# A change to a kernel

A Trainium2 kernel in raw Bass. Each change is traced through the code before it is run; then its result is given, and at the end why.

## The inputs

From the reference program:

~~~python
D_MODEL = 1024
BATCH = 1
SEQ = 2048
DEPTH = 1
DEC_BATCH = 8
DEC_SEQ = 8
PAST_LEN = 16384
PAGE_SIZE = 128
PLE_DIM = 256
MIX_WIDTH = D_MODEL
POOL_WIDTH = MIX_WIDTH // 2
POOL_WINDOWS = (2, 4, 8, 16)
POOL_GROUPS = len(POOL_WINDOWS)
POOL_GROUP_DIM = POOL_WIDTH // POOL_GROUPS
POOL_BUF = max(POOL_WINDOWS) - 1
GLA_VDIM = MIX_WIDTH - POOL_WIDTH
GLA_HEADS = 4
GLA_HEAD_V = GLA_VDIM // GLA_HEADS
GLA_KDIM = GLA_VDIM // 2
GLA_HEAD_K = GLA_KDIM // GLA_HEADS
GLA_GATE_RANK = 16
GLA_GATE_NORMALIZER = 16.0
GLA_CHUNK = 64
D_FF = 2816
CONV_W = 3
CONV_BUF = CONV_W - 1
EPS = 1e-6
SPLIT_IDX = (
    POOL_WIDTH,
    POOL_WIDTH + GLA_KDIM,
    POOL_WIDTH + 2 * GLA_KDIM,
    POOL_WIDTH + 2 * GLA_KDIM + GLA_VDIM,
    POOL_WIDTH + 2 * GLA_KDIM + GLA_VDIM + GLA_GATE_RANK,
)
IN_PROJ_DIM = SPLIT_IDX[-1] + GLA_VDIM
kernel_name = "pool_gla_hybrid_decode_step"
_drawn_inputs = setup_inputs
def setup_inputs(seed: int = 0) -> dict:
    key = jax.random.key(seed)
    ks = list(jax.random.split(key, 32))
    ctr = [0]
    def nrm(shape, scale):
        kk = ks[ctr[0]]
        ctr[0] += 1
        return jax.random.normal(kk, shape, jnp.float32) * scale
    def gain(shape):
        return 1.0 + nrm(shape, 0.02)
    Ld = (DEPTH,)
    return {
        "x_prompt": nrm((BATCH, SEQ, D_MODEL), 1.0),
        "x_sample": nrm((DEC_BATCH, DEC_SEQ, D_MODEL), 1.0),
        "state_pool": nrm(Ld + (DEC_BATCH, POOL_BUF, POOL_WIDTH), 1.0),
        "state_gla": nrm(Ld + (DEC_BATCH, GLA_HEADS, GLA_HEAD_K, GLA_HEAD_V), 1.0),
        "state_conv": nrm(Ld + (DEC_BATCH, CONV_BUF, D_FF), 1.0),
        "p_prompt": nrm(Ld + (BATCH, SEQ, PLE_DIM), 1.0),
        "p_sample": nrm(Ld + (DEC_BATCH, DEC_SEQ, PLE_DIM), 1.0),
        "g_pre_mix": gain(Ld + (D_MODEL,)),
        "w_in": nrm(Ld + (D_MODEL, IN_PROJ_DIM), D_MODEL ** -0.5),
        "w_gk2": nrm(Ld + (GLA_GATE_RANK, GLA_KDIM), GLA_GATE_RANK ** -0.5),
        "b_gk2": nrm(Ld + (GLA_KDIM,), 0.02),
        "w_pool": nrm(Ld + (POOL_GROUPS, POOL_GROUP_DIM, POOL_GROUP_DIM), POOL_GROUP_DIM ** -0.5),
        "pool_scale": gain(Ld + (POOL_WIDTH,)),
        "gla_norm": gain(Ld + (GLA_HEAD_V,)),
        "w_o": nrm(Ld + (MIX_WIDTH, D_MODEL), MIX_WIDTH ** -0.5),
        "g_post_mix": gain(Ld + (D_MODEL,)),
        "g_pre_ffn": gain(Ld + (D_MODEL,)),
        "w_up": nrm(Ld + (D_MODEL, 2 * D_FF), D_MODEL ** -0.5),
        "w_conv": nrm(Ld + (CONV_W, D_FF), CONV_W ** -0.5),
        "b_conv": nrm(Ld + (D_FF,), 0.02),
        "w_down": nrm(Ld + (D_FF, D_MODEL), D_FF ** -0.5),
        "g_post_ffn": gain(Ld + (D_MODEL,)),
        "w_ple": nrm(Ld + (PLE_DIM, D_MODEL), PLE_DIM ** -0.5),
        "w_ple_gate": nrm(Ld + (D_MODEL, D_MODEL), D_MODEL ** -0.5),
    }
def setup_inputs(seed=0):
    import zlib
    import numpy as np
    out = dict(_drawn_inputs(seed))
    spreads = {}
    factors = {'b_gk2': 6.265,
     'pool_scale': 4.401,
     'gla_norm': 6.177,
     'g_post_mix': 3.602,
     'g_pre_ffn': 2.809,
     'b_conv': 5.246,
     'g_post_ffn': 4.94}
    for name, (base, spread) in spreads.items():
        noise = np.random.default_rng([zlib.crc32(name.encode()), seed]).standard_normal(out[name].shape)
        drawn = base * np.exp(spread * noise) if base else spread * noise
        out[name] = __import__('jax').numpy.asarray(drawn.astype(out[name].dtype))
    for name, factor in factors.items():
        out[name] = (out[name] * factor).astype(out[name].dtype)
    return out
~~~

## The kernel

This version passes the check below. Parts that the changes do not touch are left out, as marked.

~~~python
from contextlib import ExitStack
import concourse.bass as bass
from concourse import mybir
F32 = mybir.dt.float32
F32R = mybir.dt.float32r
U8 = mybir.dt.uint8
ALU = mybir.AluOpType
ACT = mybir.ActivationFunctionType
P = 128
D = 1024
KD = D // P
SEQ, NSEQ, SLEN = 2048, 8, 8
TILES = 4
TOK = SEQ // TILES
HP = TOK // 2
HALF = HP + SLEN
T = 2 * HALF
NG = 4
POOLW, POOLG, HIST = 512, 4, 15
WINDOWS = (2, 4, 8, 16)
HEADS, KDIM, VDIM = 4, 64, 128
RANK = 16
FF = 2816
NF = FF // P
PLE = 256
EPS = 1e-6
LN_EXP = "natural_log_exp_and_others"
GATE_NORM = 16.0
ZS = 16 + TOK
ZW = ZS + 2 * 24
LEVELS = (64, 32, 16, 8, 4, 2, 1)
W_IN_COLS = ([768, 896] + [512, 640] + [1024 + P * j for j in range(4)] + [P * j for j in range(4)]
             + [1552 + P * j for j in range(4)])
GLOW_COL = 1536
U_IN, U_O, U_UP, U_DOWN, U_PLE, U_GATE, UNITS = 0, 16, 24, 68, 92, 94, 102
DOWN_PARTS = ((0, 8), (8, 7), (15, 7))
TICKS = 108
OUTS = 92
O_IN, O_O, O_UP, O_DOWN, O_PLE, O_GATE = 0, 16, 24, 68, 76, 84
def tick_of(unit):
    if unit < U_PLE:
        return unit
    if unit < U_GATE:
        return U_PLE + 4 * (unit - U_PLE) + 3
    return unit + 6
class Steps:
    def __init__(self, sem, names):
        self.sem, self.names, self.next = sem, list(names), 0
        assert len(set(self.names)) == len(self.names)
    def did(self, instruction, name):
        assert self.names[self.next] == name, (self.names[self.next], name)
        self.next += 1
        instruction.then_inc(self.sem, 1)
    def at(self, i, name):
        return (i + 1) * len(self.names) + self.names.index(name) + 1
    def before(self, i, name):
        return i * len(self.names) + self.names.index(name) + 1
def staggered(*kinds, n=KD):
    return [f"{kind}{s - d}" for s in range(n + len(kinds) - 1) for d, kind in enumerate(kinds)
            if 0 <= s - d < n]
PE_STEPS = (
# ... lines 62 to 68 left out
ACT_STEPS = (
# ... lines 70 to 79 left out
VEC_STEPS = (
    staggered("h", "h_lo")
    + ["gk_min", "gk", "cumsum0", "cumsum1", "states", "qk", "gap64", "operand64",
       "gap32", "scores_diag", "scores_small_diag", "scores64", "operand32",
       "gap16", "scores32", "operand16", "gap8", "scores16", "operand8", "gap4", "scores8", "operand4",
       "gap2", "scores4", "small4", "operand2", "gap1", "scores2", "small2", "operand1",
       "kd_gap", "scores1", "small1", "kd", "qb", "state0", "edges_scaled", "u_early",
       "u0", "u1", "u2", "u3", "state1", "u_lo0", "u_lo1", "state2", "state3", "mix_lo0", "u_lo2",
       "mix_lo1", "u_lo3", "state_small", "mix_lo2", "out_scaled0", "out_gated0", "mix_lo3",
       "out_scaled1", "out_gated1", "mix_lo4", "out_scaled2", "out_gated2", "mix_lo5",
       "out_scaled3", "out_gated3", "mix_lo6", "mix_lo7", "zeros_mix"]
    + staggered("mixed", "x_mixed") + staggered("f", "f_lo")
    + ["p_lo01", "p_lo23", "p_lo_small", "zeros_ffn"] + staggered("ffn", "x_ffn", "x_lo")
)
POOL_STEPS = ["window2", "window4", "window8", "window16", "z_tail", "z_history", "z_edges"]
CONSTANTS = 14
BUILT = 3 + 4 * len(LEVELS) + 7 + 1 + 4 + (1 + 3 + 7 + 15) + 3 + 2
HEAD_BANKS = (0, 0, 1, 0)
LAG = 3
CHAIN = 8
SQUARES = 32
def hybrid_layer(nc, x_prompt, x_sample, state_pool, state_gla, state_conv, p_prompt, p_sample,
                 g_pre_mix, w_in, w_gk2, b_gk2, w_pool, pool_scale, gla_norm, w_o, g_post_mix,
                 g_pre_ffn, w_up, w_conv, b_conv, w_down, g_post_ffn, w_ple, w_ple_gate,
                 y_prompt, y_sample, pool_prompt, gla_prompt, conv_prompt, pool_sample, gla_sample,
                 conv_sample):
    ctx = ExitStack()
    with ctx:
        base = [nc.sbuf_base + 31 & ~31]
        top = nc.sbuf_usable_end
        def at(name, shape, dtype, offset):
            return nc.alloc_sbuf_tensor_at(name, shape, dtype, offset=offset)
        def own(name, shape, dtype=F32):
            n = mybir.dt.size(dtype)
            for s in shape[1:]:
                n *= s
            o = base[0]
            base[0] = (o + n + 31) // 32 * 32
            assert base[0] <= top, (name, base[0], top)
            return at(name, shape, dtype, o)
        def region(words):
            o = base[0]
            base[0] += 4 * words
            assert base[0] <= top, (base[0], top)
            return o
        def placed(start, name, shape, dtype, cursor):
            n = 1
            for s in shape[1:]:
                n *= s
            t = at(name, shape, dtype, start + 4 * cursor[0])
            cursor[0] += (n + 7) // 8 * 8
            return t
# ... lines 132 to 152 left out
        S = own("S", [P, 2, P])
# ... lines 154 to 174 left out
        A = placed(scratch, "A", [P, 16, P], F32, c)
# ... lines 176 to 187 left out
        p_hi = at("p_hi", [P, 2, T], F32R, scratch + 4 * 1600)
        big = region(2 * NF * T)
        y_hi = at("y_hi", [P, NF, T], F32R, big)
        y_lo = at("y_lo", [P, NF, T], F32R, big + 4 * NF * T)
        c = [0]
        kT = placed(big, "kT", [P, 2, T], F32, c)
        qT = placed(big, "qT", [P, 2, T], F32, c)
        vT = placed(big, "vT", [P, HEADS, T], F32, c)
        ogT = placed(big, "ogT", [P, HEADS, T], F32, c)
        Z = placed(big, "Z", [P, POOLG, ZW], F32, c)
        win_a = placed(big, "win_a", [P, POOLG, ZW], F32, c)
        win_b = placed(big, "win_b", [P, POOLG, ZW], F32, c)
        u_hi = placed(big, "u_hi", [P, 2, T], F32R, c)
        u_lo = placed(big, "u_lo", [P, 2, T], F32R, c)
        cum = placed(big, "cum", [P, 2, T], F32, c)
        gap = placed(big, "gap", [P, 2, T], F32, c)
        opnd = [placed(big, f"opnd{n}", [P, 2, T], F32, c) for n in range(2)]
        v_tok = placed(big, "v_tok", [P, NG, HEADS * P], F32, c)
        v_small = placed(big, "v_small", [SLEN, 2, HEADS * P], F32, c)
        assert c[0] <= 2 * NF * T, c
        outT = at("outT", [P, HEADS, T], F32, big + 4 * 2 * (2 * T))
        out_sq = at("out_sq", [P, HEADS, T], F32, big + 4 * (6 * 2 * T + 2 * POOLG * ZW // 2))
        mixed = at("mixed", [P, KD, T], F32, big)
        c = [0]
        x_tok = placed(big, "x_tok", [P, NG, D], F32, c)
        x_small = placed(big, "x_small", [SLEN, 2, D], F32, c)
        y_tok = placed(big, "y_tok", [P, NG, D], F32, c)
        y_small = placed(big, "y_small", [SLEN, 2, D], F32, c)
        ple = placed(big, "ple", [P, KD, T], F32, c)
        sig = placed(big, "sig", [P, 2, T], F32, c)
        z_state_tok = placed(big, "z_state_tok", [2 * HIST * POOLG, P], F32, c)
        g_state_tok = placed(big, "g_state_tok", [4 * NF, P], F32, c)
        assert c[0] <= 2 * NF * T, c
        x_next = at("x_next", [P, KD, T], F32, big + 4 * (2 * NF * T - KD * T))
        assert c[0] <= 2 * NF * T - KD * T
        raw_at = big + 4 * (NG * D + 2 * D)
        raw_pool = at("raw_pool", [P, POOLG, P], F32, raw_at)
        raw_glow = at("raw_glow", [P, KD, RANK], F32, raw_at + 4 * 512)
        G = [ctx.enter_context(nc.psum_tensor(f"G{n}", [P, 2, 512], F32)) for n in range(2)]
        X = [ctx.enter_context(nc.psum_tensor(f"X{n}", [P, 2, 512], F32)) for n in range(2)]
        def halves(ps):
            return ps[:, :, 0:HALF]
        def split2(ap):
            return ap.rearrange("p (a c) -> p a c", a=2)
        def group_cols(c):
            return HALF * (c // 2) + P * (c % 2)
        def sem(name):
            return ctx.enter_context(nc.semaphore(name))
# ... lines 236 to 252 left out
        pe_s, act_s, vec_s, pool_s = sem("pe_steps"), sem("act_steps"), sem("vec_steps"), sem("pool_steps")
        pe_, act_, vec_, pool_ = (Steps(pe_s, PE_STEPS), Steps(act_s, ACT_STEPS),
                                  Steps(vec_s, VEC_STEPS), Steps(pool_s, POOL_STEPS))
        x_turned, x_moved = sem("x_turned"), sem("x_moved")
# ... lines 257 to 260 left out
        def tick(i, n):
            return i * TICKS + (n + 3)
        def evac(i, o):
            return evacuated[o % 2], i * (OUTS // 2) + (o // 2 + 2)
        def level_view(t, h, side=None):
            w = HALF if h <= 4 else HP
            v = t[:, :, :].rearrange("p d (a c) -> p (d a) c", a=2)[:, :, 0:w]
            v = v.rearrange("p s (n w) -> p s n w", w=2 * h)
            return v if side is None else v[:, :, :, h * side:h * side + h]
        block = ctx.enter_context(nc.Block())
        @block.sync
        def _(sp):
            def rows(w, first, n, col):
                return w[first:first + P * n, col].rearrange("(k p) c -> p k c", p=P)
            def load_unit(i, n, src, parts=KD):
                sp.wait_ge(lo_made, i * UNITS + (n + 1))
                sp.sem_inc(passed, 1)
                sp.dma_start(stage[n_mod(n)][:, 0:parts, :], src).then_inc(staged[n_mod(n)], 16)
            def n_mod(n):
                return n % 2 if isinstance(n, int) else n_parity[0]
            n_parity = [0]
            def load_x(tile, groups, small):
                for g in groups:
                    xp = x_prompt[0, bass.ds(tile * TOK + g * P, P), :]
                    sp.dma_start(x_tok[:, g, :], xp).then_inc(x_loaded, 16)
                if small:
                    xs = x_sample.rearrange("b s d -> s b d")[:, bass.ds(tile * 2, 2), :]
                    sp.dma_start(x_small[:, :, :], xs).then_inc(x_loaded, 16)
                    zs = state_pool[0].rearrange("b t (g c) -> (b t g) c", g=POOLG)
                    sp.dma_start(z_state_tok[:, :], zs[bass.ds(tile * 120, 120), :]).then_inc(states_loaded, 16)
                    gs = state_conv[0].rearrange("b t (f c) -> (b t f) c", f=NF)
                    sp.dma_start(g_state_tok[:, :], gs[bass.ds(tile * 88, 88), :]).then_inc(states_loaded, 16)
            load_x(0, range(NG), True)
            n = [0]
            def constant(dst, src):
                sp.dma_start(dst, src).then_inc(constants_loaded, 16)
                n[0] += 16
# ... lines 298 to 383 left out
        def _(pool):
            n = [0]
            def build(instruction):
                n[0] += 1
                instruction.then_inc(built, 1)
                pool.wait_ge(built, n[0])
# ... lines 390 to 393 left out
            sel = rms
            for n_level, h in enumerate(LEVELS):
                m = sel[:, 0:64].rearrange("p (n h) -> p n h", h=h)
                build(pool.memset(sel[:, 0:64], 1.0))
# ... lines 398 to 403 left out
            for a in range(2):
                for first in (0, P, HP):
                    build(pool.memset(keep[:, a * HALF + first:a * HALF + first + 1], 0.0))
            build(pool.memset(eps[:, :], EPS))
            for g, w in enumerate(WINDOWS):
                build(pool.memset(edge[:, g, :], 1.0 / w))
                for t in range(w - 1):
                    build(pool.memset(edge[:, g, t:t + 1], 1.0 / (t + 1)))
            build(pool.memset(z_past[:, :, :], 0.0))
            build(pool.memset(g_past[:, :, :], 0.0))
            build(pool.memset(S[:, :, :], 0.0))
            for w in (w_glow_hi, w_glow_lo):
                build(pool.memset(w[:, P:2 * P].bitcast(F32), 0.0))
            assert n[0] == BUILT, n
            with pool.Fori(0, TILES) as i:
                pool.wait_ge(y_turned, i * KD + 2)
                pool.sem_inc(passed, 1)
                pool.wait_ge(squared, i * SQUARES + KD)
                pool.sem_inc(passed, 1)
                pool.tensor_copy(xT[:, :, :], x_next[:, :, :]).then_inc(x_moved, 1)
                for o in (O_IN + 11, O_IN + 10):
                    pool.wait_ge(*evac(i, o))
                pool.wait_ge(vec_s, vec_.at(i, "states"))
                src, dst = Z, win_a
                for k, w in enumerate(WINDOWS):
                    if k:
                        pool.wait_ge(pool_s, pool_.at(i, f"window{WINDOWS[k - 1]}"))
                    pool_.did(pool.tensor_tensor(dst[:, k:, w - 1:], src[:, k:, w - 1:],
                                                 src[:, k:, w // 2 - 1:ZW - w // 2], ALU.add), f"window{w}")
                    src, dst = dst, (win_b if dst is win_a else win_a)
                tail = Z[:, :, ZS:].rearrange("p g (s t) -> p s t g", s=2)[:, :, 24 - HIST:, :]
                pool_.did(pool.tensor_copy(z_state[:, :].rearrange("p (s t g) -> p s t g", s=2, g=POOLG), tail),
                          "z_tail")
                pool_.did(pool.tensor_copy(z_past[:, :, 1:16], Z[:, :, ZS - HIST:ZS]), "z_history")
                pool.wait_ge(vec_s, vec_.at(i, "u_early"))
                pool.sem_inc(passed, 1)
                for g, w in enumerate(WINDOWS):
                    last = pool.memset(edge[:, g, :], 1.0 / w)
                pool_.did(last, "z_edges")
                pool.wait_ge(pe_s, pe_.at(i, "state_small"))
                pool.sem_inc(passed, 1)
                with pool.Fori(0, NF) as f:
# ... lines 446 to 455 left out
                    pool.tensor_copy(g_tail[:, :, :, bass.ds(f, 1)].rearrange("p s t o -> p s (t o)"),
                                     gx[:, :, 266:268]).then_inc(past_mid, 1)
            pool.wait_ge(pool_s, pool_.at(TILES - 1, "z_edges"))
            pool.tensor_copy(z_state[:, 0:60].rearrange("p (t g) -> p t g", g=POOLG),
                             z_past[:, :, 1:16].rearrange("p g t -> p t g")).then_inc(last_packed, 1)
        @block.scalar
        def _(act):
            def mod2(n):
                return n % 2 if isinstance(n, int) else parity[0]
            parity = [0]
            def split(i, n, free, parts=KD):
                s = mod2(n)
                act.wait_ge(staged[s], i * (UNITS // 2 * 16) + stage_count(n))
                act.wait_ge(ticks, tick(i, free))
                act.activation(w_hi[s][:, 0:parts, :], stage[s][:, 0:parts, :], ACT.Copy).then_inc(hi_made, 1)
            def stage_count(n):
                return (n // 2 + 1) * 16 if isinstance(n, int) else half_count[0]
            half_count = [0]
            def root(x, i, n, out=None, width=D):
                out = rms[:, :] if out is None else out
                act.activation(split2(out), halves(x), ACT.Ln, scale=1.0 / width, bias=eps[:, 0:1]).then_inc(logs, 1)
                act.wait_ge(logs, i * CHAIN + (n + 2))
                return act.activation(out, out, ACT.Exp, scale=-0.5)
            def square(src, i, n):
                act.wait_ge(summed, i * SQUARES + (n + 1))
                dst = squares[:, n % 2 if isinstance(n, int) else parity[0], :]
                act.activation(dst if len(src.shape) == 2 else split2(dst), src, ACT.Square).then_inc(squared, 1)
            act.wait_ge(credited, 1)
            def take_x(i, k, number=None):
                act.wait_ge(x_turned, i * KD + (k + 1))
                x = X[(k + 1) % 2 if isinstance(k, int) else 1 - parity[0]]
                block_ = x_next[:, k, :] if isinstance(k, int) else \
                    x_next[:, bass.ds(k, 1), :].rearrange("p o c -> p (o c)")
                act.activation(split2(block_), halves(x), ACT.Copy)
                act.wait_ge(summed, i * SQUARES + (k + 1))
                act.activation(split2(squares[:, k % 2 if isinstance(k, int) else parity[0], :]), halves(x),
                               ACT.Square).then_inc(squared, 1)
# ... lines 493 to 504 left out
            with act.Fori(0, TILES) as i:
# ... lines 506 to 516 left out
                def extras(s):
# ... lines 518 to 536 left out
                    if 4 <= s <= 10:
                        h = LEVELS[s - 4]
                        act.wait_ge(vec_s, vec_.at(i, f"gap{h}"))
                        v = level_view(gap, h)
                        act.activation(v[:, :, :, 0:h], v[:, :, :, 0:h], ACT.Exp, scale=-1.0 / GATE_NORM)
# ... lines 542 to 565 left out
                def copy_out(c):
                    act.wait_ge(pe_s, pe_.at(i, f"out{c}"))
                    act_.did(act.activation(outT[:, :, group_cols(c):group_cols(c) + P]
                                            .rearrange("p (d b) c -> p b d c", b=2),
                                            X[(c + 1) % 2][:, :, 0:2 * P].rearrange("p b (d c) -> p b d c", c=P),
                                            ACT.Copy), f"out{c}")
                def u_split(g):
                    act.wait_ge(vec_s, vec_.at(i, f"u{g}"))
                    if g >= 2:
                        act.wait_ge(pe_s, pe_.at(i, f"pool{g - 2}"))
                    w = win_a if g % 2 == 0 else win_b
                    act.activation(u_hi[:, g % 2, :].rearrange("p (a c) -> p a c", a=2)[:, :, 0:HP],
                                   w[:, g, 16:ZS].rearrange("p (a c) -> p a c", a=2), ACT.Copy)
                    act_.did(act.activation(u_hi[:, g % 2, :].rearrange("p (a c) -> p a c", a=2)[:, :, HP:],
                                            w[:, g, ZS:].rearrange("p (a c) -> p a c", a=2)[:, :, 16:], ACT.Copy),
                             f"u_hi{g}")
                def pool_split(g):
                    act.wait_ge(pe_s, pe_.at(i, f"pool{g}"))
                    act_.did(act.activation(split2(h_hi[:, g, :]), halves(X[1]), ACT.Copy,
                                            scale=scale_pool[:, g:g + 1]), f"mix_hi{g}")
                for m in range(16):
# ... lines 587 to 590 left out
                    if 8 <= m < 12:
                        g = m - 8
                        act.activation(Z[:, g, 16:ZS].rearrange("p (a c) -> p a c", a=2), src[:, :, 0:HP], ACT.Copy)
                        act.activation(Z[:, g, ZS:].rearrange("p (a c) -> p a c", a=2)[:, :, 16:],
                                       src[:, :, HP:], ACT.Copy).then_inc(evacuated[m % 2], 1)
                    else:
                        dst, at_, scale = ((kT, m, 1.0) if m < 2 else (qT, m - 2, KDIM ** -0.5) if m < 4
# ... lines 598 to 619 left out
                def head_split(h):
                    act.wait_ge(vec_s, vec_.at(i, f"out_gated{h}"))
                    act_.did(act.activation(h_hi[:, 4 + h, :], outT[:, h, :], ACT.Copy), f"mix_hi{4 + h}")
# ... lines 623 to 655 left out
                def ffn_block(f, last=False):
# ... lines 657 to 660 left out
                    act.activation(gx[:, :, 2:258], G[0][:, :, 0:HP], ACT.Copy)
                    act.activation(gx[:, :, 260:268], G[0][:, :, HP:HALF], ACT.Copy).then_inc(gate_copied, 1)
                    act.wait_ge(gate_copied, i * NF + f + 1)
                    act.wait_ge(past_in, i * NF + f + 1)
# ... lines 665 to 680 left out
                def down(j, r):
                    n, parts = U_DOWN + r + 1, DOWN_PARTS[(r + 1) % 3][1]
                    parity[0], half_count[0] = n % 2, j * 48 + (n // 2 + 1) * 16
                    split(i, j * 6 + n, j * 6 + (U_DOWN + r - 1), parts)
                    if r % 3 == 2:
                        act.wait_ge(ticks, tick(i, j * 6 + (U_DOWN + r)))
                        parity[0] = r // 3
                        square(halves(G[r // 3]), i, j * 2 + (24 + r // 3))
                        act.activation(split2(ffn_out[:, bass.ds(j * 2 + r // 3, 1), :].rearrange("p o c -> p (o c)")),
                                       halves(G[r // 3]), ACT.Copy).then_inc(evacuated[r // 3], 1)
                def p_split(x, cols, name):
                    act.wait_ge(pe_s, pe_.at(i, f"p_turned{name}"))
                    for b in range(2):
                        last = act.activation(p_hi[:, :, cols[b]:cols[b] + P],
                                              X[x][:, b, 0:256].rearrange("p (k c) -> p k c", k=2), ACT.Copy)
                    act_.did(last, f"p_hi{name}")
# ... lines 697 to 708 left out
                def copy_ple(m):
                    act.wait_ge(ticks, tick(i, U_PLE + m))
                    act.activation(split2(ple[:, m, :]), halves(G[m % 2]), ACT.Copy).then_inc(evacuated[m % 2], 1)
                def x_split(m):
                    act.wait_ge(vec_s, vec_.at(i, f"x_ffn{m}"))
                    act_.did(act.activation(h_hi[:, m, :], xT[:, m, :], ACT.Copy), f"x_hi{m}")
# ... lines 715 to 731 left out
                def gate(j, r):
                    act.wait_ge(ticks, tick(i, j * 2 + (tick_of(U_GATE) + r)))
                    act.wait_ge(y_turned, i * KD + j * 2 + (r + 1))
                    act.activation(split2(sig[:, r % 2, :]), halves(G[r % 2]), ACT.Sigmoid)\
                       .then_inc(evacuated[r % 2], 1)
                def copy_y(j, r):
                    act.wait_ge(y_turned, i * KD + j * 2 + (r + 3))
                    cols = bass.ds(j * (2 * P) + r * P, P)
                    act.activation(y_tok[:, :, cols], X[r % 2][:, 0, :].rearrange("p (g c) -> p g c", c=P), ACT.Copy)
                    act.activation(y_small[:, :, cols], X[r % 2][0:SLEN, 1, 0:2 * P].rearrange("p (a c) -> p a c", a=2),
                                   ACT.Copy).then_inc(y_copied, 1)
# ... lines 743 to 748 left out
                def gate_step(j, r):
                    n = U_GATE + r + 1
                    parity[0], half_count[0] = n % 2, j * 16 + (n // 2 + 1) * 16
                    split(i, j * 2 + n, j * 2 + (tick_of(U_GATE) + r - 1))
                    gate(j, r)
# ... lines 754 to 774 left out
        def _(dve):
            par = [0]
            def slot(n):
                return n % 2 if isinstance(n, int) else par[0]
            def exact(t):
                return t.bitcast(F32)
            def split(i, n, parts=KD):
                s = slot(n)
                dve.wait_ge(hi_made, i * UNITS + (n + 1))
                dve.tensor_tensor(w_lo[s][:, 0:parts, :], stage[s][:, 0:parts, :], exact(w_hi[s][:, 0:parts, :]),
                                  ALU.subtract).then_inc(lo_made, 1)
            def step(instruction, name):
                vec_.did(instruction, name)
            def own(i, name):
                dve.wait_ge(vec_s, vec_.at(i, name))
            def add_square(i, n):
                dve.wait_ge(squared, i * SQUARES + (n + 1))
                dve.wait_ge(summed, i * SQUARES + (n + 2))
                dve.tensor_tensor(total[:, :], total[:, :], squares[:, slot(n), :], ALU.add).then_inc(summed, 1)
            def sum_x(i, n, k=None):
                if k == 0:
                    dve.wait_ge(squared, i * SQUARES + 1)
                    dve.tensor_copy(total[:, :], squares[:, 0, :]).then_inc(summed, 1)
                else:
                    add_square(i, n)
# ... lines 800 to 816 left out
            with dve.Fori(0, TILES) as i:
                def scaled(m, x, gain, name, before, ready=None):
                    if m >= 2:
                        dve.wait_ge(act_s, act_.at(i, f"{before}_hi{m - 2}"))
                        own(i, f"{before}_lo{m - 2}")
                    elif ready:
                        dve.wait_ge(act_s, act_.at(i, ready))
                    step(dve.scalar_tensor_tensor(normed[:, m % 2, :], x[:, m, :], gains[:, gain, m:m + 1],
                                                  rms[:, :], ALU.mult, ALU.mult), name)
                def rest(m, name, hi_name, own_name):
                    dve.wait_ge(act_s, act_.at(i, hi_name))
                    own(i, own_name)
                    step(dve.tensor_tensor(h_lo[:, m, :], normed[:, m % 2, :], exact(h_hi[:, m, :]),
                                           ALU.subtract), name)
# ... lines 831 to 836 left out
                        rest(s - 1, f"h_lo{s - 1}", f"h_hi{s - 1}", f"h{s - 1}")
                def gap_step(h):
                    v = level_view(cum, h)
                    mid = v[:, :, :, h - 1:h].broadcast_to(list(v.shape))
                    step(dve.tensor_tensor(level_view(gap, h), v, mid, ALU.subtract), f"gap{h}")
                def operand_step(h, n):
                    dve.wait_ge(act_s, act_.at(i, f"decay{h}"))
                    if n >= 2:
                        dve.wait_ge(pe_s, pe_.at(i, f"scores{4 * h}" if 4 * h > 4 else f"small{4 * h}"))
                    elif n == 1:
                        dve.wait_ge(pe_s, pe_.at(i, "diag"))
                    dve.tensor_tensor(level_view(opnd[n % 2], h, 0), level_view(kT, h, 0), level_view(gap, h, 0), ALU.mult)
                    step(dve.tensor_tensor(level_view(opnd[n % 2], h, 1), level_view(qT, h, 1), level_view(gap, h, 1),
                                           ALU.mult), f"operand{h}")
                def take_scores(h, x, before):
                    dve.wait_ge(pe_s, pe_.at(i, f"scores{h}"))
                    own(i, before)
                    dve.sem_inc(passed, 1)
                    nb = 64 // h
                    out = A[:, :, :].rearrange("p r (n w) -> p r n w", w=2 * h)[:, :, :, h:]
                    mask = masks[:, LEVELS.index(h), :].rearrange("p (o n h) -> p o n h", o=1, h=h)
                    data = X[x][:, :, :].rearrange("p b (r n h) -> p (b r) n h", n=nb, h=h)
                    step(dve.copy_predicated(out, mask.broadcast_to([P, 16, nb, h]), data), f"scores{h}")
                def take_small(h, x, before):
                    dve.wait_ge(pe_s, pe_.at(i, f"small{h}"))
                    own(i, before)
                    dve.sem_inc(passed, 1)
                    nb = SLEN // 2 // h
                    for b in range(2):
                        out = A_s[:, 4 * b:4 * b + 4, :].rearrange("p r (n w) -> p r n w", w=2 * h)[:, :, :, h:]
                        mask = masks[0:SLEN, LEVELS.index(h), 0:SLEN // 2].rearrange("p (o n h) -> p o n h", o=1, h=h)
                        data = X[x][0:SLEN, b, 0:16].rearrange("p (r n h) -> p r n h", n=nb, h=h)
                        last = dve.copy_predicated(out, mask.broadcast_to([SLEN, 4, nb, h]), data)
                    step(last, f"small{h}")
                def update_state(c):
                    dve.wait_ge(act_s, act_.at(i, f"out{c}"))
                    if c:
                        own(i, f"state{c - 1}")
                    col = group_cols(c) + P - 1
                    for d in range(2):
                        for b in range(2):
                            r = slice(64 * b, 64 * b + 64)
                            last = dve.scalar_tensor_tensor(
                                S[r, d, :], S[r, d, :], cum[r, d, col:col + 1],
                                X[(c + 1) % 2][r, d, 256 + P * b:256 + P * b + P], ALU.mult, ALU.add)
                    step(last, f"state{c}")
                def extras(s):
                    if s == 1:
# ... lines 885 to 893 left out
                        for d in range(2):
                            step(dve.tensor_tensor_scan(cum[:, d, :], keep[:, :], gap[:, d, :], 0.0, ALU.mult, ALU.add),
                                 f"cumsum{d}")
                    if s == 2:
                        dve.wait_ge(stored_y, i * 32 + 32)
                        dve.wait_ge(act_s, act_.at(i, "pool_history"))
                        dve.wait_ge(pool_s, pool_.before(i, "z_history"))
                        dve.memset(Z[:, :, 0:1], 0.0)
                        dve.memset(Z[:, :, ZS:].rearrange("p g (s t) -> p g s t", s=2)[:, :, :, 0:1], 0.0)
                        dve.tensor_copy(Z[:, :, 1:16], z_past[:, :, 1:16])
                        for q in range(2):
                            last = dve.tensor_copy(Z[:, :, ZS + 24 * q + 1:ZS + 24 * q + 16],
                                                   z_in[:, 60 * q:60 * q + 60].rearrange("p (t g) -> p g t", g=POOLG))
                        step(last, "states")
                    if s == 4:
                        dve.wait_ge(x_moved, i + 1)
                        for o in (2, 3):
                            dve.wait_ge(*evac(i, o))
                        own(i, "cumsum1")
                        step(dve.tensor_tensor(opnd[1][:, :, :], qT[:, :, :], kT[:, :, :], ALU.mult), "qk")
                        gap_step(64)
                        operand_step(64, 0)
                    if s == 5:
                        own(i, "operand64")
                        gap_step(32)
                        dve.wait_ge(pe_s, pe_.at(i, "diag"))
                        diag = X[0][:, :, 0:8].unsqueeze(3).broadcast_to([P, 2, 8, P])
                        eye = ident[:, :].rearrange("p (o q c) -> p o q c", o=1, q=1).broadcast_to([P, 2, 8, P])
                        step(dve.tensor_tensor(A[:, :, :].rearrange("p (b r) t -> p b r t", b=2), eye, diag, ALU.mult),
                             "scores_diag")
                        diag = X[0][0:SLEN, :, 8:12].unsqueeze(3).broadcast_to([SLEN, 2, 4, SLEN])
                        eye = ident[0:SLEN, 0:SLEN].rearrange("p (o q c) -> p o q c", o=1, q=1)\
                            .broadcast_to([SLEN, 2, 4, SLEN])
                        step(dve.tensor_tensor(A_s[:, :, :].rearrange("p (b r) t -> p b r t", b=2), eye, diag, ALU.mult),
                             "scores_small_diag")
                        take_scores(64, 1, "scores_diag")
                        operand_step(32, 1)
                    if 6 <= s <= 10:
                        n = s - 4
                        h = LEVELS[n]
                        own(i, f"operand{2 * h}")
                        gap_step(h)
                        take_scores(2 * h, (n + 0) % 2, f"scores{4 * h}")
# ... lines 937 to 939 left out
                    if s == 11:
                        own(i, "operand1")
                        v = cum[:, :, :].rearrange("p d (a c) -> p (d a) c", a=2)
                        g = gap[:, :, :].rearrange("p d (a c) -> p (d a) c", a=2)
                        vp = v[:, :, 0:HP].rearrange("p s (b c) -> p s b c", c=P)
                        dve.tensor_tensor(g[:, :, 0:HP].rearrange("p s (b c) -> p s b c", c=P),
                                          vp[:, :, :, P - 1:P].broadcast_to([P, 4, 2, P]), vp, ALU.subtract)
                        step(dve.tensor_tensor(g[:, :, HP:], v[:, :, HALF - 1:HALF].broadcast_to([P, 4, SLEN]),
                                               v[:, :, HP:], ALU.subtract), "kd_gap")
                        take_scores(1, 1, "scores2")
                        take_small(1, 0, "small2")
# ... lines 951 to 963 left out
                def pooled():
                    dve.wait_ge(pool_s, pool_.at(i, "window16"))
                    for w_, first in ((win_a, 0), (win_b, 1)):
                        early = w_[:, first:POOLG:2, 16:32]
# ... lines 968 to 977 left out
                def u_rest(g):
                    dve.wait_ge(act_s, act_.at(i, f"u_hi{g}"))
                    own(i, f"u{g}")
                    w = win_a if g % 2 == 0 else win_b
                    lo, hi = split2(u_lo[:, g % 2, :]), split2(exact(u_hi[:, g % 2, :]))
                    dve.tensor_tensor(lo[:, :, 0:HP], w[:, g, 16:ZS].rearrange("p (a c) -> p a c", a=2),
                                      hi[:, :, 0:HP], ALU.subtract)
                    step(dve.tensor_tensor(lo[:, :, HP:], w[:, g, ZS:].rearrange("p (a c) -> p a c", a=2)[:, :, 16:],
                                           hi[:, :, HP:], ALU.subtract), f"u_lo{g}")
                def pool_rest(g):
                    dve.wait_ge(act_s, act_.at(i, f"mix_hi{g}"))
                    step(dve.scalar_tensor_tensor(split2(h_lo[:, g, :]), halves(X[1]), scale_pool[:, g:g + 1],
                                                  split2(exact(h_hi[:, g, :])), ALU.mult, ALU.subtract), f"mix_lo{g}")
# ... lines 991 to 1047 left out
                def ffn_block(f, last=False):
# ... lines 1049 to 1052 left out
                    for t in (1, 0):
                        dve.scalar_tensor_tensor(cg[:, :, :], gx[:, :, t:t + 266], taps[:, t, bass.ds(f, 1)], cg[:, :, :],
                                                 ALU.mult, ALU.add).then_inc(tapped, 1)
                        if t:
                            dve.wait_ge(tapped, i * (2 * NF) + f * 2 + 3)
# ... lines 1058 to 1073 left out
                def p_rest(x, cols, name):
                    dve.wait_ge(act_s, act_.at(i, f"p_hi{name}"))
                    for b in range(2):
                        last = dve.tensor_tensor(p_lo[:, :, cols[b]:cols[b] + P],
                                                 X[x][:, b, 0:256].rearrange("p (k c) -> p k c", k=2),
                                                 exact(p_hi[:, :, cols[b]:cols[b] + P]), ALU.subtract)
                    step(last, f"p_lo{name}")
# ... lines 1081 to 1116 left out
                def gate(j, r):
                    if isinstance(j, int):
                        flat = lambda t: t[:, r, :]
                    else:
                        flat = lambda t: t[:, bass.ds(j * 2 + r, 1), :].rearrange("p o c -> p (o c)")
                    dve.wait_ge(evacuated[r % 2], i * (OUTS // 2) + j + ((O_GATE + r) // 2 + 2))
                    dve.tensor_tensor(sig[:, r % 2, :], sig[:, r % 2, :], flat(ple), ALU.mult).then_inc(gated, 1)
                    dve.wait_ge(gated, i * KD + j * 2 + (r + 1))
                    dve.tensor_tensor(sig[:, r % 2, :], flat(xT), sig[:, r % 2, :], ALU.add).then_inc(added, 1)
# ... lines 1126 to 1142 left out
        def _(pe):
            drained = {0: None, 1: None}
            def use(i, x, steps, name):
                if drained[x]:
                    s, n = drained[x]
                    pe.wait_ge(s.sem, s.at(i, n))
                drained[x] = (steps, name)
            def product(ps, lhs_hi, lhs_lo, rhs_hi, rhs_lo, start=True, stop=True):
                for n, (l, r) in enumerate(((lhs_hi, rhs_hi), (lhs_lo, rhs_hi), (lhs_hi, rhs_lo))):
                    for a in range(2):
                        last = pe.matmul(ps[:, a, 0:HALF], l, r[:, HALF * a:HALF * a + HALF],
                                         start=start and n == 0, stop=stop and n == 2)
                return last
            def unit(i, n, s, o, hi, lo, first=0, parts=KD, start=True, stop=True, ready=None):
                pe.wait_ge(lo_made, i * UNITS + (n + 3))
                if start:
                    pe.wait_ge(evacuated[o[0]], i * (OUTS // 2) + o[1])
                for k in range(parts):
                    if ready:
                        pe.wait_ge(vec_s, vec_.at(i, ready(k)))
                    last = product(G[o[0]], w_hi[s][:, k, :], w_lo[s][:, k, :], hi[:, first + k, :],
                                   lo[:, first + k, :], start and k == 0, stop and k == parts - 1)
                last.then_inc(ticks, 1)
# ... lines 1166 to 1178 left out
            def out_of(o):
                return o % 2, o // 2 + 1
            def ones_sum(x, src):
                for a in range(2):
                    last = pe.matmul(X[x][:, a, 0:HALF], ones[:, :], src[:, HALF * a:HALF * a + HALF],
                                     start=True, stop=True)
                return last
            def turn(out, in_, n=P):
                return pe.transpose(out, in_, ident[0:n, 0:n])
            pe.wait_ge(built, 3)
            pe.wait_ge(credited, 1)
            def turn_x(k, x):
                cols = slice(k * P, k * P + P)
                for g in range(NG):
                    turn(X[x][:, g // 2, P * (g % 2):P * (g % 2) + P], x_tok[:, g, cols])
                for a in range(2):
                    last = turn(X[x][:, a, HP:HALF], x_small[:, a, cols], SLEN)
                last.then_inc(x_turned, 1)
# ... lines 1197 to 1205 left out
            with pe.Fori(0, TILES) as i:
# ... lines 1207 to 1217 left out
                    pe.wait_ge(vec_s, vec_.at(i, f"h_lo{k}"))
                    last = product(X[1], w_glow_hi[:, RANK * k:RANK * k + P], w_glow_lo[:, RANK * k:RANK * k + P],
                                   h_hi[:, k, :], h_lo[:, k, :], k == 0, k == KD - 1)
                    if k == KD - 1:
                        pe_.did(last, "glow")
                    last = product(G[0], w_hi[0][:, k, :], w_lo[0][:, k, :], h_hi[:, k, :], h_lo[:, k, :],
                                   k == 0, k == KD - 1)
                last.then_inc(ticks, 1)
                def head_rows(b):
                    return slice(64 * b, 64 * b + 64)
                def scores(h, x):
                    use(i, x, vec_, f"scores{h}")
                    t = opnd[LEVELS.index(h) % 2]
                    pe.wait_ge(vec_s, vec_.at(i, f"operand{h}"))
                    for d in range(2):
                        for c in range(NG):
                            for b in range(2):
                                keys = t[head_rows(b), d, group_cols(c):group_cols(c) + P]
                                queries = keys.rearrange("p (n w) -> p n w", w=2 * h)[:, :, h:]
                                col = 64 * (4 * d + c)
                                last = pe.matmul(X[x][:, b, col:col + 64], keys, queries, start=True, stop=True)
                    pe_.did(last, f"scores{h}")
                def small_tokens(t, b, d, a):
                    return t[head_rows(b), d, HALF * a + HP:HALF * a + HALF]
                def small_scores(h, x):
                    use(i, x, vec_, f"small{h}")
                    pe.sem_inc(passed, 1)
                    t = opnd[LEVELS.index(h) % 2]
                    for d in range(2):
                        for a in range(2):
                            for b in range(2):
                                keys = small_tokens(t, b, d, a)
                                queries = keys.rearrange("p (n w) -> p n w", w=2 * h)[:, :, h:]
                                col = 4 * (2 * d + a)
                                last = pe.matmul(X[x][0:SLEN, b, col:col + 4], keys, queries, start=True, stop=True)
                    pe_.did(last, f"small{h}")
                def out_chunk(c):
                    x = (c + 1) % 2
                    use(i, x, act_, f"out{c}")
                    pe.wait_ge(vec_s, vec_.at(i, f"state{c - 1}" if c else "qb"))
                    cols = slice(group_cols(c), group_cols(c) + P)
                    for h in range(HEADS):
                        d, b = h // 2, h % 2
                        out = X[x][:, b, P * d:P * d + P]
                        pe.matmul(out, v_tok[:, c, P * h:P * h + P], A[:, 8 * b + 4 * d + c, :],
                                  start=True, stop=False)
                        pe.matmul(out, S[head_rows(b), d, :], qT[head_rows(b), d, cols], start=False, stop=True)
                    for d in range(2):
                        last = pe.matmul(X[x][:, d, 256:512], kd_tok[:, c, d, :],
                                         v_tok[:, c, 256 * d:256 * d + 256], start=True, stop=True)
                    pe_.did(last, f"out{c}")
                def pool_group(g, ready=None):
                    use(i, 1, vec_, f"mix_lo{g}")
                    if ready:
                        pe.wait_ge(vec_s, vec_.at(i, ready))
                    pe_.did(product(X[1], w_pool_hi[:, g, :], w_pool_lo[:, g, :], u_hi[:, g % 2, :], u_lo[:, g % 2, :]),
                            f"pool{g}")
                def extras(s):
                    if s == 0:
                        pe.wait_ge(act_s, act_.at(i, "glow"))
                        for d in range(2):
                            use(i, d, vec_, "gk_min")
                            for a in range(2):
                                last = pe.matmul(X[d][:, a, 0:HALF], w_gk[:, P * d:P * d + P],
                                                 squares[0:RANK, 0, HALF * a:HALF * a + HALF], start=True, stop=True)
                            pe_.did(last, f"gk{d}")
                    if s == 4:
# ... lines 1285 to 1371 left out
                use(i, 1, act_, "pool_state")
                pe.wait_ge(pool_s, pool_.at(i, "z_tail"))
                pe_.did(turn(X[1][0:120, 0, 0:P], z_state[:, :]), "pool_state_turned")
                def mixed_block(k):
                    return f"mix_lo{k}"
# ... lines 1377 to 1431 left out
                def turn_y(r):
                    pe.wait_ge(added, i * KD + (r + 1))
                    if r < KD - 1:
                        pe.wait_ge(squared, (i + 1) * SQUARES + (r + 2))
                    x = r % 2
                    block_ = sig[:, x, :]
                    for c in range(NG):
                        turn(X[x][:, 0, P * c:P * c + P], block_[:, group_cols(c):group_cols(c) + P])
                    for a in range(2):
                        last = turn(X[x][0:SLEN, 1, P * a:P * a + P], block_[:, HALF * a + HP:HALF * a + HALF])
                    last.then_inc(y_turned, 1)
# ... lines 1443 to 1468 left out
_INS = ['x_prompt', 'x_sample', 'state_pool', 'state_gla', 'state_conv', 'p_prompt', 'p_sample', 'g_pre_mix',
        'w_in', 'w_gk2', 'b_gk2', 'w_pool', 'pool_scale', 'gla_norm', 'w_o', 'g_post_mix', 'g_pre_ffn', 'w_up',
        'w_conv', 'b_conv', 'w_down', 'g_post_ffn', 'w_ple', 'w_ple_gate']
_OUTS = [(1, SEQ, D), (NSEQ, SLEN, D), (1, 1, HIST, POOLW), (1, 1, HEADS, KDIM, VDIM), (1, 1, 2, FF),
         (1, NSEQ, HIST, POOLW), (1, NSEQ, HEADS, KDIM, VDIM), (1, NSEQ, 2, FF)]
def kernel(**inputs):
# ... lines 1475 to 1479 left out
    for name in _INS:
        a = _np.ascontiguousarray(inputs[name])
        arrays[f"in_{name}_dram"] = a
        args.append(nc.dram_tensor(f"in_{name}_dram", a.shape, F32, kind="ExternalInput").ap())
    for n, shape in enumerate(_OUTS):
        args.append(nc.dram_tensor(f"out_{n}_dram", shape, F32, kind="ExternalOutput").ap())
# ... lines 1486 to 1489 left out
~~~

## The check

Each version is built for the chip and then run in the instruction-level simulator with its race detector on. The run must end, and the outputs must be finite and agree with the reference within bounds. A version can fail by a data race, a semaphore race, a deadlock, NaN or inf, wrong values, a read of memory that it has not written, or a refusal by the build. The simulator fills memory that was never written with NaN and refuses most reads of bytes that still belong to an earlier tile.

## Change 1, to the kernel above

~~~diff
--- before.py
+++ after.py
@@ -91,7 +91,7 @@
     + staggered("mixed", "x_mixed") + staggered("f", "f_lo")
     + ["p_lo01", "p_lo23", "p_lo_small", "zeros_ffn"] + staggered("ffn", "x_ffn", "x_lo")
 )
-POOL_STEPS = ["window2", "window4", "window8", "window16", "z_tail", "z_history", "z_edges"]
+POOL_STEPS = ["query_zeros", "window2", "window4", "window8", "window16", "z_tail", "z_history", "z_edges"]
 CONSTANTS = 14
 BUILT = 3 + 4 * len(LEVELS) + 7 + 1 + 4 + (1 + 3 + 7 + 15) + 3 + 2
 HEAD_BANKS = (0, 0, 1, 0)
@@ -205,6 +205,8 @@
         v_tok = placed(big, "v_tok", [P, NG, HEADS * P], F32, c)
         v_small = placed(big, "v_small", [SLEN, 2, HEADS * P], F32, c)
         assert c[0] <= 2 * NF * T, c
+        queries = [at(f"queries{n}", [P, 2, 2, 2, P], F32, big + 4 * (6 * 2 * T + 3 * POOLG * ZW + n * 2 * T))
+                   for n in range(2)]
         outT = at("outT", [P, HEADS, T], F32, big + 4 * 2 * (2 * T))
         out_sq = at("out_sq", [P, HEADS, T], F32, big + 4 * (6 * 2 * T + 2 * POOLG * ZW // 2))
         mixed = at("mixed", [P, KD, T], F32, big)
@@ -418,6 +420,9 @@
             with pool.Fori(0, TILES) as i:
                 pool.wait_ge(y_turned, i * KD + 2)
                 pool.sem_inc(passed, 1)
+                for q in queries:
+                    last = pool.memset(q[:, :, :, :, :].rearrange("p d a b t -> p (d a b t)"), 0.0)
+                pool_.did(last, "query_zeros")
                 pool.wait_ge(squared, i * SQUARES + KD)
                 pool.sem_inc(passed, 1)
                 pool.tensor_copy(xT[:, :, :], x_next[:, :, :]).then_inc(x_moved, 1)
@@ -846,8 +851,19 @@
                     elif n == 1:
                         dve.wait_ge(pe_s, pe_.at(i, "diag"))
                     dve.tensor_tensor(level_view(opnd[n % 2], h, 0), level_view(kT, h, 0), level_view(gap, h, 0), ALU.mult)
-                    step(dve.tensor_tensor(level_view(opnd[n % 2], h, 1), level_view(qT, h, 1), level_view(gap, h, 1),
-                                           ALU.mult), f"operand{h}")
+                    if h <= 4:
+                        side = lambda t: t[:, :, :].rearrange("p d (a c) -> p (d a) c", a=2)[:, :, HP:]\
+                            .rearrange("p s (n w) -> p s n w", w=2 * h)[:, :, :, h:]
+                        dve.tensor_tensor(side(opnd[n % 2]), side(qT), side(gap), ALU.mult)
+                    if n == 0:
+                        dve.wait_ge(pool_s, pool_.at(i, "query_zeros"))
+                    for b in range(2):
+                        r = slice(64 * b, 64 * b + 64)
+                        right = lambda t: t[r, :, :].rearrange("p d (a c) -> p (d a) c", a=2)[:, :, 0:HP]\
+                            .rearrange("p s (n w) -> p s n w", w=2 * h)[:, :, :, h:]
+                        out = queries[n % 2][r, :, :, b, :].rearrange("p d a (n h) -> p (d a) n h", h=h)
+                        last = dve.tensor_tensor(out, right(qT), right(gap), ALU.mult)
+                    step(last, f"operand{h}")
                 def take_scores(h, x, before):
                     dve.wait_ge(pe_s, pe_.at(i, f"scores{h}"))
                     own(i, before)
@@ -855,7 +871,7 @@
                     nb = 64 // h
                     out = A[:, :, :].rearrange("p r (n w) -> p r n w", w=2 * h)[:, :, :, h:]
                     mask = masks[:, LEVELS.index(h), :].rearrange("p (o n h) -> p o n h", o=1, h=h)
-                    data = X[x][:, :, :].rearrange("p b (r n h) -> p (b r) n h", n=nb, h=h)
+                    data = X[x][:, :, :].rearrange("p d (r n h) -> p (d r) n h", n=nb, h=h)
                     step(dve.copy_predicated(out, mask.broadcast_to([P, 16, nb, h]), data), f"scores{h}")
                 def take_small(h, x, before):
                     dve.wait_ge(pe_s, pe_.at(i, f"small{h}"))
@@ -919,7 +935,7 @@
                         dve.wait_ge(pe_s, pe_.at(i, "diag"))
                         diag = X[0][:, :, 0:8].unsqueeze(3).broadcast_to([P, 2, 8, P])
                         eye = ident[:, :].rearrange("p (o q c) -> p o q c", o=1, q=1).broadcast_to([P, 2, 8, P])
-                        step(dve.tensor_tensor(A[:, :, :].rearrange("p (b r) t -> p b r t", b=2), eye, diag, ALU.mult),
+                        step(dve.tensor_tensor(A[:, :, :].rearrange("p (r b) t -> p b r t", b=2), eye, diag, ALU.mult),
                              "scores_diag")
                         diag = X[0][0:SLEN, :, 8:12].unsqueeze(3).broadcast_to([SLEN, 2, 4, SLEN])
                         eye = ident[0:SLEN, 0:SLEN].rearrange("p (o q c) -> p o q c", o=1, q=1)\
@@ -1227,15 +1243,14 @@
                     return slice(64 * b, 64 * b + 64)
                 def scores(h, x):
                     use(i, x, vec_, f"scores{h}")
-                    t = opnd[LEVELS.index(h) % 2]
+                    n = LEVELS.index(h) % 2
                     pe.wait_ge(vec_s, vec_.at(i, f"operand{h}"))
                     for d in range(2):
                         for c in range(NG):
-                            for b in range(2):
-                                keys = t[head_rows(b), d, group_cols(c):group_cols(c) + P]
-                                queries = keys.rearrange("p (n w) -> p n w", w=2 * h)[:, :, h:]
-                                col = 64 * (4 * d + c)
-                                last = pe.matmul(X[x][:, b, col:col + 64], keys, queries, start=True, stop=True)
+                            last = pe.matmul(X[x][:, d, P * c:P * c + P].rearrange("p (b t) -> p b t", b=2),
+                                             opnd[n][:, d, group_cols(c):group_cols(c) + P],
+                                             queries[n][:, d, c // 2, :, 64 * (c % 2):64 * (c % 2) + 64],
+                                             start=True, stop=True)
                     pe_.did(last, f"scores{h}")
                 def small_tokens(t, b, d, a):
                     return t[head_rows(b), d, HALF * a + HP:HALF * a + HALF]
@@ -1259,7 +1274,7 @@
                     for h in range(HEADS):
                         d, b = h // 2, h % 2
                         out = X[x][:, b, P * d:P * d + P]
-                        pe.matmul(out, v_tok[:, c, P * h:P * h + P], A[:, 8 * b + 4 * d + c, :],
+                        pe.matmul(out, v_tok[:, c, P * h:P * h + P], A[:, 8 * d + 2 * c + b, :],
                                   start=True, stop=False)
                         pe.matmul(out, S[head_rows(b), d, :], qT[head_rows(b), d, cols], start=False, stop=True)
                     for d in range(2):
~~~

### Trace

1. The diff, hunk by hunk.
- `POOL_STEPS` gains "query_zeros" first: 8 names on `pool_s`.
- `queries0/1`, `[P,2,2,2,P]` F32, are placed by address inside `big`.
- Pool clears both after the `y_turned` wait.
- `operand_step`: the full right-side write to `opnd` becomes a small-token write (`side`, h <= 4) plus two half-partition writes into `queries`.
- `take_scores` reads X as (d, r); `scores_diag` writes A as `(r b)`.
- PE `scores` uses K=128 with `opnd` as keys and `queries` as moving operand.
- `out_chunk` indexes A by `8*d+2*c+b`.

2. Addresses. T=528 and ZW=576. kT, qT, vT and ogT end at word 6336; Z, win_a and win_b end at 13248. So `queries0` is 13248..14271, over `u_hi`, and `queries1` is 14304..15327, over `u_lo` (14304..15359). `cum` starts at 15360, so neither reaches it. From the previous tile the space holds `y_lo` (11616..23231) and `ple` (12288..16511).

3. Can Pool's clear hit live `ple`? ACT's `gate` waits for `i*KD+j*2+(r+1)`, which fits two initial credits. Pool's `i*KD+2` then means that all earlier turns are done. Each `turn_y` waits on `added`, which follows the DVE read of `flat(ple)`. The earlier `y_lo` matmuls precede on PE, whose matmuls complete in order. On tile 0, `raw_pool` and `raw_glow` lie at 6144..6783, clear of the memset. No overlap remains unordered.

4. Can `u_hi` or `u_lo` overwrite live queries? `u_split` waits for vec `u{g}`, after "scores1" in `VEC_STEPS`, and that step waited for PE `scores1`. `u_lo` is a later DVE write. The order holds.

5. Query reuse. n=0 waits for "query_zeros"; n=1 follows on DVE and touches `queries1`, unread so far in this tile. At h=16, n=2 waits for PE `scores64`, the last reader of `queries0`; at h=1 the wait is `small4`, the same wait that guards `opnd`. PE's step list is left out, but this guard already has to cover `scores4`.

6. Semaphore counts. `at(0,"query_zeros")` is 8+0+1=9. `before(i,"z_history")` is 8i+7, i.e. all seven steps through z_history of the preceding tile after an initial credit of 8. The crediting line is left out; the names list itself gives the length used by every printed wait. Pool's new increment needs only the `y_turned` wait that already stood there, so no cycle forms.

7. Shapes at h=64: `right` is [64,4,2,64], and `out` is [64,(2*2),2,64] with d stride 512 and a stride 256, so `(d a)` merges. At h=1 both are [64,4,128,1]. `side` at h=4 is [P,4,1,4]. For b=1 both inputs and output start at partition 64, so there are no mixed quadrants. PE output is [128,2,64] in bank d at columns 128c..128c+127; moving is [128,2,64]. Four groups fill 512 columns, within one bank.

8. Zero padding and A indices. Queries of head b occupy partitions 64b..64b+63 of slot b; the other half stays zero, so K=128 gives one head's product. Column 128c+64b+t is r=2c+b, and A index 8d+2c+b. The diagonal still has PSUM bank b and r=4d+c; `(r b)` sends it to 2(4d+c)+b, the same index. `out_chunk` matches: d=1, c=3, b=1 gives 15. Its output has three free dimensions, as `diag` already had.

9. Who now writes the key columns of `opnd`? The removed line wrote `level_view(opnd[n % 2], h, 1)`. Side 0 remains: at h=64, n=0, columns 0..63 of each 128-token group. PE still reads `opnd[n][:, d, group_cols(c):group_cols(c) + P]`, all 128. For `opnd[1]` the printed "qk" instruction fills everything. For `opnd[0]` there is no printed full write before `scores64`.

10. Could old bytes cover it on tile 0? `gap` is 16416..17471, so `opnd[0]` is 17472..18527. `z_state_tok` covers 17568..17695 on 120 partitions and `g_state_tok` covers 17696..17823 on 88. Words 17824..18527 lie before `x_next` at 19008, and `y_lo` has not been produced. Group c=2, d=0 has right columns 328..391, words 17800..17863: part lies outside every earlier tensor. For d=1 (from 18000) all right columns do. By the printed lines these are NaN on the first trip. `side` does not help: it runs only for h <= 4 and covers only tokens past HP.

11. Does the mask contain it? Unwritten stationary columns 64..127 become output partitions 64..127; `copy_predicated` with the level-64 mask should select left keys only, since right keys are not causal sources there. Final A could stay finite. On the printed lines the matmul nevertheless reads those unwritten columns, which hold the NaN fill.

12. The left-out part of `extras(s == 1)` computes gk_min and gk, and could use `opnd[0]` as a temporary. If it filled all columns, the stale values would be finite and masked, and the concern would vanish. No printed line does so; `cumsum` reads `gap` and writes `cum`, which could equally serve. The wait `x_moved` before "qk" shows only that `opnd[1]` is first written there. Later levels reread `opnd[0]` with the same untouched columns, so nothing printed heals them.

13. Weighing. Layout, zeroing, reuse and semaphores hold. The one exposed access is PE's full-width key read of `opnd[0]` at h=64 on tile 0, whose right-side writer was removed. On the printed lines it meets NaN fill on every schedule, at the first `scores64` matmul. The forecast is NaN on the way, with real doubt because a hidden temporary could have initialised the buffer and the mask discards those rows.

Verdict before the run: it produces NaN or inf (chance of passing: 45 in 100).

### Result

The version passed the check.

## Why change 1 passed

A near version failed with a data race:

~~~text
RaceCondition: Serialization hazard (Pool instruction with Q7 core 0 writing SBUF partitions 64-79 then Pool instruction with Q7 core 4 writing SBUF partitions 64-79): the earlier instruction is Pool instruction #81 and engine Pool is only synchronized with Pool instructions through #79 when the current instruction issues; two Q7 cores both reading, or both writing, the same 16 SBUF partitions at the same time can corrupt data and hang the Pool engine (seen on trn2 hardware). Make the Pool engine wait for the earlier instruction's completion before it issues the current one.
Earlier instruction:
[cut]
~~~

From that version to this one:

~~~diff
--- before.py
+++ after.py
@@ -421,8 +421,6 @@
                 pool.wait_ge(y_turned, i * KD + 2)
                 pool.sem_inc(passed, 1)
-                for b in range(2):
-                    for q in queries:
-                        last = pool.memset(q[64 * (1 - b):64 * (1 - b) + 64, :, :, b, :]
-                                           .rearrange("p d a t -> p (d a) t"), 0.0)
+                for q in queries:
+                    last = pool.memset(q[:, :, :, :, :].rearrange("p d a b t -> p (d a b t)"), 0.0)
                 pool_.did(last, "query_zeros")
                 pool.wait_ge(squared, i * SQUARES + KD)
~~~

The easiest break is the new clear on Pool. The near version cleared `q[64 * (1 - b):64 * (1 - b) + 64, :, :, b, :]`. For b = 0 the operand starts at partition 64, and the Q7 cores of a Pool compute instruction are counted from that start partition, so core 0 writes partitions 64-79, as the message says. A following full-width Pool instruction has core 4 there. The message names that order, core 0 then core 4, with Pool synchronized only through #79. The later instruction is likely `pool.tensor_copy(xT[:, :, :], x_next[:, :, :])`: the b = 1 clears cover partitions 0-63 only, and the waits on `y_turned` and `squared` do not wait for the clears. The message text is cut, so the pair is not certain.

The passing line `pool.memset(q[:, :, :, :, :].rearrange("p d a b t -> p (d a b t)"), 0.0)` starts at partition 0. Core 4 then owns 64-79 in the clears and in the copy, so no two cores share 16 partitions. The clear also zeroes the live halves, which is safe because DVE waits on "query_zeros" before its first write.

The `opnd[0]` right key columns are read without a printed write at h=64. They reach only output partitions that the level mask should discard; and since this matmul's read of memory that the kernel had not written would fail the check, the pass means that an unprinted line wrote them.

On a chip. No chip run of this version is shown, and a pass in the simulator leaves that open.

The trace in hindsight. Step 13 went wrong: "On the printed lines it meets NaN fill on every schedule". Step 9 established only that no printed line fills those columns, and step 12 had allowed another writer, so "every schedule" was unfounded. The run found no NaN. Step 11 had the useful part: key columns become output partitions and `copy_predicated` drops the right ones, which, with each level's left keys freshly written, keeps stale finite values there out of A. Step 12 was also wrong that later levels reread `opnd[0]` "with the same untouched columns": the side 0 writes at h=16, 4 and 1 fill part of them, for example columns 64..79 and 96..111 of each 128-token group at h=16.

No step visited the new Pool memsets beside their neighbour on the same engine. Steps 3 and 6 checked overlap with other engines' data and semaphore counts, not Pool against Pool. The printed operands, all starting at partition 0 and spanning 128 partitions, show that each Q7 core keeps its own 16 partitions; that was the reason the clear is safe, and it was never stated.

The recounted offsets (13248, 14304, 17472, 19008) and the counts 9 and 8i+7 are right.

To carry over. When a change adds Pool compute instructions and Pool does not wait for the earlier instruction's completion between one of them and another Pool instruction, compare start partitions, writes with writes and reads with reads: a slice starting at 64 beside a full-width operand puts two Q7 cores on the same 16 partitions, while operands that all start at 0 do not.
